# A change to a kernel

A Trainium2 kernel in raw Bass. Each change is traced through the code before it is run; then its result is given, and at the end why.

## The inputs

From the reference program:

~~~python
D_MODEL = 1024
BATCH = 1
SEQ = 256
DEPTH = 2
N_MIXERS = 2
N_CONV_LAYERS = (DEPTH + 1) // 2
N_ATTN_LAYERS = DEPTH // 2
N_HEADS = 16
HEAD_DIM = D_MODEL // N_HEADS
MOBA_BLOCK = 256
MOBA_TOP_K = 3
Q_CHUNK = 64
CONV_WIDTH = 31
D_FF = 4 * D_MODEL
N_MOD = 6
EPS = 1e-6
GRID_W = 64
CTX_LEN = 256
CHUNK = 128
A_WIDTH = 2 * D_MODEL
A_GROUPS = 8
A_GW = A_WIDTH // A_GROUPS
HEAD_DIM_2 = 64
N_HEADS_2 = D_MODEL // HEAD_DIM_2
N_KV_HEADS = N_HEADS_2 // 4
GQA_GROUP = N_HEADS_2 // N_KV_HEADS
B_WIDTH = N_HEADS_2 * HEAD_DIM_2
KV_WIDTH = N_KV_HEADS * HEAD_DIM_2
WINDOW = 128
ATT_BLOCK = 128
BAND = ATT_BLOCK + 2 * WINDOW
ROPE_AXIS_DIM = HEAD_DIM_2 // 2
ROPE_BASE = 10000.0
LN_EPS = 1e-5
NEG_INF = -1e30
_drawn_inputs = setup_inputs
def setup_inputs(seed=0):
    out = dict(first_inputs(seed))
    for name, value in second_inputs(seed + 1).items():
        if name != "x":
            out[name + "_2"] = value
    return out
def setup_inputs(seed=0):
    import zlib
    import numpy as np
    out = dict(_drawn_inputs(seed))
    spreads = {}
    factors = {'conv_b_in': 8.0,
     'conv_dw_b': 7.645,
     'conv_ln_b': 8.0,
     'conv_b_out': 8.0,
     'attn_q_norm_g': 8.0,
     'attn_k_norm_g': 6.382,
     'ctx_2': 8.0,
     'c_ctx_2': 4.108,
     'ada_b_2': 8.0,
     'ln_b_2': 4.027,
     'a_ln_g_2': 8.0,
     'a_ln_b_2': 8.0,
     'a_b_s_2': 8.0,
     'b_w_in_2': 2.703,
     'b_sink_2': 64.0,
     'b_w_out_2': 2.768}
    for name, (base, spread) in spreads.items():
        noise = np.random.default_rng([zlib.crc32(name.encode()), seed]).standard_normal(out[name].shape)
        drawn = base * np.exp(spread * noise) if base else spread * noise
        out[name] = __import__('jax').numpy.asarray(drawn.astype(out[name].dtype))
    for name, factor in factors.items():
        out[name] = (out[name] * factor).astype(out[name].dtype)
    return out
~~~

## The kernel

This version passes the check below. Parts that the changes do not touch are left out, as marked.

~~~python
import math
from contextlib import ExitStack
import numpy as np
import concourse.bass as bass
from concourse import mybir
P = 128
D = 1024
KT = D // P
T = 256
UC = 256
UNIT = KT * UC
RING = 4
SPLITS = 2
PAIRS = 3
HEADS = 16
# ... lines 16 to 18 left out
SHIFTS = 4
STEPS = 8
CHANS = P // SHIFTS
REACH = T + SHIFTS * (STEPS - 1)
DIAGS = 2 * STEPS * SHIFTS
# ... lines 24 to 36 left out
UNITS = []
for j in range(4):
    UNITS += [("conv_a", j), ("conv_g", j)]
CONV_OUT = len(UNITS)
# ... lines 41 to 43 left out
QKV = len(UNITS)
UNITS += [("q", j) for j in range(4)] + [("k", j) for j in range(4)] + [("v", j) for j in range(4)]
WO = len(UNITS)
# ... lines 47 to 57 left out
MIX_B = len(UNITS)
UNITS += [("b_q", j) for j in range(4)] + [("b_z", 0), ("b_z", 1), ("b_k", 0)]
UNITS += [("b_z", 2), ("b_z", 3), ("b_v", 0)]
B_OUT = len(UNITS)
UNITS += [("b_out", j) for j in range(4)]
NW = len(UNITS)
VECTORS = [(block, layer, part) for block, parts in ((1, 6), (2, 3)) for layer in range(2)
           for part in range(parts)]
VEC = {v: i for i, v in enumerate(VECTORS)}
MOD_BEFORE = [0] * NW
# ... lines 68 to 74 stand in the diff
    46, 47, 48, 49, 50, 51, 52, 53,
    55, 56, 62, 64,
# ... lines 77 to 85 left out
WHERE = []
BESIDE = {}
_done = len(FIRST_CHUNKS)
for s in range(NW):
# ... lines 90 to 95 left out
    WHERE.append(len(STREAM))
    STREAM.append(("w", s))
    if two_rows:
        assert len(two_rows) == 1
        BESIDE[s] = len(STREAM)
        STREAM += two_rows
NS = len(STREAM)
EARLY = FIRST_UNITS + 1
PLACES = RING + 2
def place(n):
    return n if n < EARLY else n - EARLY + RING if n < EARLY + 2 else (n - 2) % RING
# ... lines 107 to 114 stand in the diff
def mod_ops(vi):
    block, layer, part = VECTORS[vi]
# ... lines 117 to 121 left out
def consumed(n):
    return n + 1 - FIRST_UNITS
# ... lines 124 to 130 left out
JOINED += [B_OUT, B_OUT + 1, B_OUT + 2]
ON_X = ("w2", "wo", "b_out")
DRAINED = []
ACT_DONE = {}
X_DONE = {}
_n = {"act": 0, "dve": 0, "x": 0, "value": 0, "sum": 0}
for w, u in enumerate(UNITS):
# ... lines 138 to 140 left out
    else:
        _n[who] += 4 * (u[1] % 2) if u[0] == "a_v" else UPDATES.get(u[0], 1)
        ACT_DONE[w], X_DONE[w] = _n["act"], _n["x"]
# ... lines 144 to 155 left out
AHEAD = {MLP0 + 1: 1, QKV + 1: 0, MLP1 + 1: 1, MIX_B + 1: 2}
BEHIND = (WO + 1, B_OUT + 1)
# ... lines 158 to 200 left out
def build(nc, stream, first_in, cols_in, cond_in, const_in, x_in, ctx_in, ws_in, bs_in, out):
    with ExitStack() as ctx:
        def sb(name, shape, dt=F32):
            return ctx.enter_context(nc.sbuf_tensor(name, shape, dt))
        def sem(name):
            return ctx.enter_context(nc.semaphore(name))
# ... lines 207 to 213 left out
        V = sb("V", [P, 8192])
        HT = sb("HT", [P, KT * T])
        cond = sb("cond", [P, 2, D])
# ... lines 217 to 225 left out
        GX = sb("GX", [P, 1024])
# ... lines 227 to 239 left out
        sm = sb("sm", [P, 3, 12])
        prod = ctx.enter_context(nc.psum_tensor("prod", [P, PAIRS, 1024], F32))
# ... lines 242 to 258 left out
        by_head = SM[:, 0, 0:KT * HEADS]
        spread = GX[0:HEADS, :]
        rk = SM[0:HEADS, 0, T:2 * T]
        rq = rows[0:HEADS, 0, :]
# ... lines 263 to 267 left out
        U = V[:, 0:KT * (T + PAD)].rearrange("p (k t) -> p k t", k=KT)
        CV = V[:, 2304:2304 + 2048].rearrange("p (k t) -> p k t", k=KT)
        TS = V[:, 4352:4352 + 2048].rearrange("p (k t) -> p k t", k=KT)
        Q = V[:, 0:2048].rearrange("p (k t) -> p k t", k=KT)
        K1 = V[:, 2048:4096].rearrange("p (k t) -> p k t", k=KT)
        V1 = V[:, 4096:6144].rearrange("p (t c) -> p t c", t=2)
        VA = V[:, :].rearrange("p (t c) -> p t c", t=4)
        K2 = V[:, 2048:3072].rearrange("p (k t) -> p k t", k=2)
        V2 = V[:, 3072:4096].rearrange("p (t c) -> p t c", t=4)
# ... lines 277 to 283 left out
        SZ = V[:, 4096:6144].rearrange("p (k t) -> p k t", k=KT)
        H2 = V[:, 6144:8192].rearrange("p (k t) -> p k t", k=KT)
        H = HT[:, :].rearrange("p (k t) -> p k t", k=KT)
        GU = [HT[:, 0:1024], GX[:, :]]
        TZ = HT[:, 1024:2048]
# ... lines 289 to 293 left out
        cond_2 = V[:, 6144:6144 + 2 * D].rearrange("p (i d) -> p i d", i=2)
        cond_t = V[:, 2304:2304 + 2 * D].rearrange("p (i d) -> p i d", i=2)
# ... lines 296 to 302 stand in the diff
        first_at += [flat[:, D * i:D * (i + 1)] for i in range(2)]
        first_at += [m[:, :, :].rearrange("p a b -> p (a b)") for m in (WS, BS, SM)] + [GX[:, :]]
        cond_row = cond[0:1, 1, :]
# ... lines 306 to 312 stand in the diff
              cond[:, :, :].rearrange("p b n -> p (b n)")[:, 0:3 * 513].rearrange("p (b n) -> p b n", b=3)]
        PT2 = V[:, 6144:8192].rearrange("p (o b n) -> p o b n", o=2, b=2)
# ... lines 315 to 359 left out
        drained = {"act": sem("drained_act"), "dve": sem("drained_dve"), "x": x_updated,
                   "value": sem("drained_values"),
                   "sum": sem("blocks_summed")}
        block_copied = sem("block_copied")
        x_scaled = sem("x_scaled")
        x_restored = sem("x_restored")
        diag_ready = sem("diag_ready")
        shifted_act = sem("shifted_act")
        u_shifted = [sem(f"u_shifted{b}") for b in range(2)]
        conv_summed = sem("conv_summed")
        conv_copied = sem("conv_copied")
        padded = sem("padded")
        gate_sigmoid = sem("gate_sigmoid")
        silu_done = sem("silu_done")
# ... lines 374 to 415 left out
        pair_exp = sem("pair_exp")
        pair_inverse = sem("pair_inverse")
        scaled_dve = sem("scaled_dve")
        scaled_pool = sem("scaled_pool")
        pair_turned = sem("pair_turned")
        pair_copied = sem("pair_copied")
# ... lines 422 to 427 left out
        def pair(w):
            return prod[:, w % PAIRS, :]
        def conv_bank(j):
            if j == 3:
                return tiles(CONV_OUT - 1, T)
            bank = prod[:, 2, 0:2 * T] if j == 2 else misc[:, j, :]
            return bank.rearrange("p (i t) -> p i t", i=2)
        def halves(w):
            if w in AHEAD:
                if AHEAD[w] == 2:
                    return XH[:, :, T:2 * T], XL[:, :, T:2 * T]
                c = UNIT * AHEAD[w]
# ... lines 440 to 443 left out
        def value_bank(c, t):
            if c % 2:
# ... lines 446 to 452 stand in the diff
        def tiles(w, n):
            return pair(w).rearrange("p (i t) -> p i t", i=2)[:, :, 0:n]
        A_OUT_2 = UNITS.index(("a_out", 1, 0))
        @block.sync
        def _(sp):
# ... lines 458 to 471 left out
            for n in range(FIRST_UNITS, NS):
                if EARLY <= n < EARLY + 2:
                    sp.wait_ge(first_dotted, n)
                elif EARLY + 2 <= n < EARLY + 2 + FIRST_UNITS:
                    sp.wait_ge(unit_done, n - EARLY - 1)
                elif n == EARLY + 2 + FIRST_UNITS:
                    sp.wait_ge(unit_consumed, consumed(FIRST_UNITS))
                elif n > EARLY + 2 + FIRST_UNITS:
                    sp.wait_ge(unit_consumed, consumed(n - RING))
                sp.dma_start(places[PLACE[n]], stream[n]).then_inc(slot_loaded[PLACE[n]], 16)
                if n == WHERE[MLP0 + 20]:
                    sp.wait_ge(acts_lo, SET[2])
                    sp.dma_start(cond_2, cond_in[:, 1:3, :]).then_inc(cond_loaded, 16)
                if n == WHERE[MLP1 + RING]:
                    sp.wait_ge(acts_lo, SET[5])
                    sp.dma_start(C[:, :, :], ctx_in).then_inc(ctx_loaded, 16)
                if n == WHERE[MLP0 + 4]:
                    sp.wait_ge(conv_summed, 4)
# ... lines 490 to 508 left out
        def _(act):
            A = nc.scalar.activation
            def split_hi(w):
                n = WHERE[w]
                act.wait_ge(slot_loaded[PLACE[n]], 16 * LOADS[n])
                if w >= FIRST_UNITS + SPLITS:
                    act.wait_ge(unit_done, w - 4 if w in AHEAD else w - SPLITS + 1)
                A(halves(w)[0], places[PLACE[n]].rearrange("p (k c) -> p k c", k=KT),
                  ACT.Copy).then_inc(weight_hi, 1)
# ... lines 518 to 538 left out
                        .then_inc(acts_hi, 1)
            def modulated_hi(m, src, c, which):
# ... lines 541 to 554 stand in the diff
                    A(CV[:, 2 * j + i, :], conv_bank(j)[:, i, :], ACT.Identity,
                      bias=cl("conv_dw_b", 2 * j + i)).then_inc(conv_copied, 1)
            def copy_block(w):
# ... lines 558 to 567 left out
                A(dst, tiles(w, 2 * T)[:, :, T:2 * T], ACT.Copy).then_inc(block_copied, 1)
            def gelu_values(w, places):
                c = UNITS[w][1] // 2
                for n in places:
# ... lines 572 to 576 left out
                    A(VA[:, t, 512 * c:512 * (c + 1)], value_bank(c, t), ACT.Gelu_apprx_tanh)\
                        .then_inc(drained["value"], 1)
            def drain(w):
# ... lines 580 to 585 left out
                elif w in JOINED:
                    act.wait_ge(drained["sum"], DRAINED[w][1])
# ... lines 588 to 592 left out
                if kind == "conv_g":
                    j = u[1]
                    for i in range(2):
                        if j >= 1:
                            act.wait_ge(drained["dve"], DRAINED[w - 2][1])
                        A(EV[:, j % 2, i * T:(i + 1) * T], tiles(w, T)[:, i, :], ACT.Sigmoid,
                          bias=cl("conv_b_in", 8 + 2 * j + i)).then_inc(gate_sigmoid, 1)
                elif kind == "conv_out":
                    j = u[1]
                    act.wait_ge(mod_step, MOD_DONE[2])
                    if j < 2:
                        act.wait_ge(drained["dve"], DRAINED[CONV_OUT - 1][1])
# ... lines 605 to 613 left out
                elif kind == "w1":
# ... lines 615 to 620 left out
                    A(ei, ei if w in JOINED else tiles(w, T), ACT.Relu).then_inc(drained["act"], 1)
                    act.wait_ge(drained["act"], ACT_DONE[w])
                    A(ei, ei, ACT.Square).then_inc(f_sq, 1)
                    act.wait_ge(f_sq, f + 1)
                    A(F_hi[:, u[2] % 2, 2 * u[3]:2 * u[3] + 2, :], ei, ACT.Copy).then_inc(f_hi, 1)
                elif kind in ("q", "k"):
# ... lines 627 to 630 left out
                    A(sq[:, 2 * j:2 * j + 2, :], dst[:, 2 * j:2 * j + 2, :] if w in JOINED else tiles(w, T),
                      ACT.Square).then_inc(drained["act"], 1)
                elif kind == "v":
                    j = u[1]
                    A(V1[:, :, UC * j:UC * (j + 1)],
                      pair(w)[:, 0:2 * UC].rearrange("p (t c) -> p t c", t=2), ACT.Copy)\
                        .then_inc(drained["act"], 1)
# ... lines 638 to 643 left out
                elif kind == "a_u":
# ... lines 645 to 647 left out
                    A(GU[j % 2], pair(w), ACT.Gelu_apprx_tanh).then_inc(drained["act"], 1)
                elif kind == "a_z":
# ... lines 650 to 656 left out
                    A(G_hi[:, 2 * (j % 4):2 * (j % 4) + 2, :], GU[j % 2].rearrange("p (i t) -> p i t", i=2),
                      ACT.Copy).then_inc(g_hi, 1)
                elif kind == "b_k":
                    A(K2[:, :, :], tiles(w, 2 * T), ACT.Copy).then_inc(drained["act"], 1)
                elif kind == "b_v":
                    A(V2[:, :, :], pair(w).rearrange("p (t c) -> p t c", t=4), ACT.Copy)\
                        .then_inc(drained["act"], 1)
                elif kind == "b_q":
                    j = u[1]
                    A(Q[:, 2 * j:2 * j + 2, :], tiles(w, T), ACT.Copy).then_inc(drained["act"], 1)
                elif kind == "b_z":
                    j = u[1]
                    if j >= 2:
                        act.wait_ge(drained["dve"], DRAINED[UNITS.index(("b_z", j - 2))][1])
# ... lines 671 to 687 left out
            def attention_1(a, b):
                for p in range(a, b):
                    if 5 <= p < KT + 5:
                        k = p - 5
                        act.wait_ge(alibi_out, k + 1)
                        A(XH[:, k, 0:T], misc[:, k % 2, 0:T], ACT.Copy).then_inc(acts_hi, 1)
                    def exponents(off):
                        b = p % 3
                        for t, (a, c) in enumerate(((0, P), (P, 3 * P))):
                            i = 2 * off + t
                            act.wait_ge(alibi_max, 4 * p + i + 1)
                            A(S1[off][:, b, a:c], S1[off][:, b, a:c], ACT.Exp,
                              bias=sm[:, b, i:i + 1], scale=-1.0,
                              accum_out=sm[:, b, 4 + i:5 + i]).then_inc(alibi_exp, 1)
                    if p < KT:
                        exponents(0)
                    if 2 <= p < KT + 2:
                        h = p - 2
                        act.wait_ge(alibi_turned, 2 * h + 1)
                        A(PT1[0][:, h % 2, :], prod[:, 1, 0:3 * P], ACT.Copy).then_inc(alibi_copied_act, 1)
                    if p < KT:
                        exponents(1)
                    if p == KT + 2:
                        split_hi(WO + 1)
            def roped_tiles_hi(a, b):
                for n in range(a, b):
# ... lines 714 to 719 stand in the diff
                        roped_tiles_hi(4, 5)
                    if p >= 6 and p % 2 == 0:
# ... lines 722 to 727 stand in the diff
                            act.wait_ge(pair_max, 2 * p + off + 1)
# ... lines 729 to 740 stand in the diff
                if n in (MLP0, QKV, MLP1):
                    i, s, shift = {MLP0: (2, 2, 3), QKV: (3, 3, 6), MLP1: (4, 5, 9)}[n]
# ... lines 743 to 745 left out
                elif n == CONV_OUT:
# ... lines 747 to 750 left out
                    for k in range(KT + 1):
# ... lines 752 to 755 left out
                        if k >= 1:
                            act.wait_ge(silu_done, k)
                            A(XH[:, k - 1, 0:T], TS[:, k - 1, :], ACT.Copy).then_inc(acts_hi, 1)
                elif n == WO:
                    attention_1(2, KT + 5)
                elif n == MIX_A:
                    act.wait_ge(row_sums, 1)
                    act.wait_ge(f_lo, 32)
                    A(RSB, misc[:, :, :].rearrange("p a (b c) -> p (a b) c", c=P), ACT.Copy)\
                        .then_inc(row_copied, 1)
                    act.wait_ge(acts_lo, SET[8])
                    A(X[:, :, :], X[:, :, :], ACT.Copy, scale=ALPHA).then_inc(x_scaled, 1)
                elif n == MIX_B:
# ... lines 769 to 771 left out
                    A(rows[:, 2, :], rs_row(5), ACT.Copy).then_inc(rs_copied, 1)
                elif n == B_OUT:
                    attention_2(2, HEADS + 5)
# ... lines 775 to 777 left out
            A(cond[:, 0, :], pair(2), ACT.Copy).then_inc(cond_ready, 1)
            act.wait_ge(params_loaded, 32)
            A(beta_x[:, :], cl("ln_b_2", 0, 8), ACT.Copy, scale=ALPHA).then_inc(beta_ready, 1)
# ... lines 781 to 785 left out
            for q in range(4):
# ... lines 787 to 792 left out
                A(XH[:, 2 * q:2 * q + 2, 0:T], H[:, 2 * q:2 * q + 2, :], ACT.Copy).then_inc(acts_hi, 2)
            split_hi(FIRST_UNITS)
            for s in range(FIRST_UNITS, NW + 2):
# ... lines 796 to 799 left out
                if s == WO + 1:
                    attention_1(0, 2)
# ... lines 802 to 814 stand in the diff
                if s + 1 in AHEAD:
# ... lines 816 to 820 left out
                if s >= 2 and s - 2 not in JOINED and s - 1 != A_OUT_2 and UNITS[s - 2][0] != "conv_g":
                    drain(s - 2)
# ... lines 823 to 828 stand in the diff
                    act.wait_ge(cond_loaded, 32)
                    A(cond_t, cond_2, ACT.Sigmoid).then_inc(cond_sigmoid, 1)
# ... lines 831 to 846 left out
                if s == CTX_AT + 4:
                    act.wait_ge(acts_lo, SET[7])
                    A(C[:, :, :], C[:, :, :], ACT.Copy, scale=ALPHA).then_inc(x_scaled, 1)
# ... lines 850 to 856 left out
                if s == NW:
# ... lines 858 to 867 left out
        def _(pool):
            scale = nc.gpsimd.tensor_scalar
            def set_sink(p):
                for off in range(2):
                    h = head_of(p // 2, off)
                    scale(S2[off][:, p % 3, 512:513], cl("sink", h), -1.0, None, ALU.mult)\
                        .then_inc(sink_set, 1)
            pool.wait_ge(params_loaded, 32)
            scale(neg_sink[:, :], cl("sink", 0, HEADS), -1.0, None, ALU.mult).then_inc(sink_negated, 1)
# ... lines 877 to 883 stand in the diff
            for p in range(KT):
                pool.wait_ge(alibi_inverse, p + 1)
                for t, (a, c) in enumerate(((0, P), (P, 3 * P))):
                    m = S1[1][:, p % 3, a:c]
                    scale(m, m, sm[:, p % 3, 10 + t:11 + t], None, ALU.mult).then_inc(alibi_scaled_pool, 1)
# ... lines 889 to 892 left out
            for p in range(HEADS):
                pool.wait_ge(pair_inverse, p + 1)
                m = S2[1][:, p % 3, 0:512]
                scale(m, m, sm[:, p % 3, 5:6], None, ALU.mult).then_inc(scaled_pool, 1)
                if p + 3 < HEADS:
                    set_sink(p + 3)
        @block.vector
        def _(dve):
            vec = nc.vector
            stt, ts, tt = vec.scalar_tensor_tensor, vec.tensor_scalar, vec.tensor_tensor
            count = {"x": 0, "mod": 0, "dots": 0}
            def split_lo(w):
                n = WHERE[w]
                hi, lo = halves(w)
                split = w if w in AHEAD else w + 2 if w + 1 in AHEAD else w + 1
                dve.wait_ge(weight_hi, split - FIRST_UNITS)
                ins = tt(lo, places[PLACE[n]].rearrange("p (k c) -> p k c", k=KT),
                         hi.bitcast(F32), ALU.subtract)
                if w in AHEAD:
                    assert WHERE[w] == WHERE[w - 1] + 1
                    ins.then_inc(ahead_split, 1)
                    dve.wait_ge(ahead_split, sorted(AHEAD).index(w) + 1)
                else:
                    ins.then_inc(unit_consumed, 2 if w + 1 in AHEAD else 1)
# ... lines 917 to 920 left out
            def dots(n, pieces=(0, 1)):
                _, vi, quarter = STREAM[n]
                block_no = VECTORS[vi][0]
                dve.wait_ge(slot_loaded[PLACE[n]], 16 * LOADS[n])
                got = dot[:, vi % 2]
                if quarter == 0 and vi >= 2 and 0 in pieces:
                    dve.wait_ge(mod_step, MOD_DONE[vi - 2])
                for i in pieces:
                    k = 2 * quarter + i
                    w = places[PLACE[n]][:, i * D:(i + 1) * D]
                    if block_no == 2:
                        vec.tensor_tensor_reduce(scrap, w, cond[:, 0, :], 1.0, 0.0, ALU.mult, ALU.add,
                                                 got[:, 0, k:k + 1]).then_inc(dot_done, 1)
                        dve.wait_ge(dot_done, count_dots())
                        ins = vec.tensor_tensor_reduce(w, w, cond[:, 1, :], 1.0, 0.0, ALU.mult, ALU.add,
                                                       got[:, 1, k:k + 1])
                    else:
                        ins = vec.tensor_tensor_reduce(w, w, cond[:, 0, :], 1.0, 0.0, ALU.mult, ALU.add,
                                                       got[:, 0, k:k + 1])
                    if i == 1:
                        ins.then_inc(unit_consumed, 1)
                if n == LAST_CHUNK[vi] and 1 in pieces:
                    finish_vector(vi)
# ... lines 944 to 1018 left out
            def centre(n, src):
# ... lines 1020 to 1022 left out
                ts(mu, bank[:, T:2 * T], 1.0 / D, None, ALU.mult).then_inc(mean_ready, 1)
# ... lines 1024 to 1026 left out
            def take_first_mean(n, src, count):
                dve.wait_ge(first_summed, FIRST_INDEX[n] + 1)
                ts(first_mu, misc[:, 0, T:2 * T], 1.0 / (P * FIRST_MEAN[n]), None, ALU.mult).then_inc(mean_ready, 1)
# ... lines 1030 to 1042 left out
            def take_rest_mean(n, src, eps):
# ... lines 1044 to 1051 left out
                ts(token_rs[:, :], misc[:, 0, 0:2], 1.0 / D, eps, ALU.mult, ALU.add).then_inc(var_prep, 1)
                dve.wait_ge(rest_turned, m + 1)
                ts(mean, prod[:, RS_PAIR[n], 0:2], 1.0 / D, None, ALU.mult).then_inc(var_prep, 1)
# ... lines 1055 to 1060 left out
                stt(out=token_rs[:, :], in0=prod[:, RS_PAIR[n], 512:514], scalar=1.0 / D, in1=less,
                    op0=ALU.mult, op1=ALU.add).then_inc(var_prep, 1)
                dve.wait_ge(var_prep, done + 5)
                vec.reciprocal(token_rs[:, :], token_rs[:, :]).then_inc(var_prep, 1)
# ... lines 1065 to 1071 left out
            def variance(n, eps):
# ... lines 1073 to 1078 left out
                ts(var, bank, 1.0 / D, eps, ALU.mult, ALU.add).then_inc(var_prep, 1)
                dve.wait_ge(var_prep, VAR_DONE[n] - 1)
                vec.reciprocal(var, var).then_inc(var_prep, 1)
            def build_blocks(j):
                if j == 0:
                    dve.wait_ge(late_loaded, 32)
# ... lines 1085 to 1091 stand in the diff
            def scale_tile(n, k, src, dst, gain):
                if n in FIRST_MEAN:
# ... lines 1094 to 1110 left out
            def modulate_and_split(s, m, src, c, first, a):
                for k in range(a, a + 3):
                    if k < a + 2:
                        ts(H[:, k, :], src[:, k, :], mod2[:, 1, m, k:k + 1],
# ... lines 1115 to 1120 left out
            def join(w):
# ... lines 1122 to 1127 left out
                tt(dst, tiles(w, T), dst, ALU.add).then_inc(drained["sum"], 1)
            def drain(w, parts=(0, 1)):
# ... lines 1130 to 1135 left out
                if kind == "conv_g":
# ... lines 1137 to 1144 left out
                    ins.then_inc(drained["dve"], 1)
# ... lines 1146 to 1158 left out
                elif kind in ("w2", "wo", "b_out"):
# ... lines 1160 to 1162 left out
                    for i in range(2):
# ... lines 1164 to 1168 left out
                        if w in JOINED:
                            dve.wait_ge(drained["sum"], DRAINED[w][1])
# ... lines 1171 to 1187 left out
                elif kind == "a_v":
# ... lines 1189 to 1192 left out
                    for n, t in enumerate(value_order(c)):
                        dve.wait_ge(drained["value"], 4 * c + n + 1)
# ... lines 1195 to 1227 left out
                elif kind == "b_z":
# ... lines 1229 to 1232 left out
                    tt(SZ[:, 2 * j:2 * j + 2, :], tiles(w, T), ei, ALU.mult)\
                        .then_inc(drained["dve"], 1)
# ... lines 1235 to 1256 left out
            def qk_norm(w):
                if w == QKV + 4:
                    dve.wait_ge(q_sum, 1)
                    ts(rq, misc[0:HEADS, 0, 0:T], 1.0 / DH, EPS, ALU.mult, ALU.add).then_inc(q_prep, 1)
                    dve.wait_ge(q_prep, 1)
                    vec.reciprocal(rq, rq).then_inc(q_prep, 1)
                if w == QKV + 5:
                    dve.wait_ge(q_rstd, 1)
                    ts(rq, rq, slopes, None, ALU.mult).then_inc(q_prep, 1)
# ... lines 1266 to 1272 left out
                if w == QKV + 8:
                    dve.wait_ge(k_sum, 1)
                    ts(rk, misc[0:HEADS, 0, 0:T], 1.0 / DH, EPS, ALU.mult, ALU.add).then_inc(k_prep, 1)
                    dve.wait_ge(k_prep, 1)
                    vec.reciprocal(rk, rk).then_inc(k_prep, 1)
# ... lines 1278 to 1285 left out
            def norm_values():
                dve.wait_ge(v_stats, 16)
                for t in range(4):
                    vec.bn_aggr(mv[:, t, :], bst[:, t, :, :]).then_inc(v_prep, 1)
                dve.wait_ge(v_prep, 4)
                ts(vr[:, :], mv[:, :, 1], LN_EPS, None, ALU.add).then_inc(v_prep, 1)
                dve.wait_ge(v_prep, 5)
                vec.reciprocal(vr[:, :], vr[:, :]).then_inc(v_prep, 1)
# ... lines 1294 to 1297 left out
            def mix_values(j):
# ... lines 1299 to 1312 left out
                dve.wait_ge(drained["act"], ACT_DONE[w])
                g = GU[j % 2]
                tt(g, g, SM[:, :, :].rearrange("p i t -> p (i t)"), ALU.mult).then_inc(g_dve, 1)
            def mix_gates(j, w):
# ... lines 1317 to 1319 left out
                ts(TZ, TZ, 0.5, 0.5, ALU.mult, ALU.add).then_inc(g_dve, 1)
                dve.wait_ge(g_dve, n + 6)
                tt(TZ, pair(w), TZ, ALU.mult).then_inc(drained["dve"], 1)
                dve.wait_ge(drained["dve"], DRAINED[w][1])
# ... lines 1324 to 1329 left out
            def attention_1(a, b):
                dve.wait_ge(params_loaded, 112)
                for p in range(a, b):
                    def maxima(off):
                        b = p % 3
                        slope = 2.0 ** (-8.0 * (2 * p + off + 1) / HEADS)
                        for t, (a, c) in enumerate(((0, P), (P, 3 * P))):
                            i = 2 * off + t
                            vec.tensor_tensor_reduce(
                                S1[off][:, b, a:c], score_pair(p)[:, 512 * off + a:512 * off + c],
                                alibi[:, a:c], -slope, 3.0e38, ALU.add, ALU.min,
                                sm[:, b, i:i + 1]).then_inc(alibi_max, 1)
# ... lines 1342 to 1353 left out
                    if 1 <= p <= KT:
                        e = (p - 1) % 3
                        dve.wait_ge(alibi_exp, 4 * p)
                        vec.reciprocal(sm[:, e, 8:12], sm[:, e, 4:8]).then_inc(alibi_inverse, 1)
                        dve.wait_ge(alibi_inverse, p)
                        for t, (a, c) in enumerate(((0, P), (P, 3 * P))):
                            m = S1[0][:, e, a:c]
                            ts(m, m, sm[:, e, 8 + t:9 + t], None, ALU.mult).then_inc(alibi_scaled_dve, 1)
                    if 2 <= p < KT + 2:
                        h = p - 2
# ... lines 1364 to 1372 stand in the diff
                        if p >= 3:
                            dve.wait_ge(pair_turned, 2 * (p - 3) + 2)
                        for off in range(2):
                            h = head_of(k, off)
                            vec.tensor_tensor_reduce(
# ... lines 1378 to 1390 stand in the diff
                        k = (p - 5) // 2
                        dve.wait_ge(pair_out, 2 * (k + 1))
# ... lines 1393 to 1398 left out
            def boundary(n):
# ... lines 1400 to 1405 left out
                elif n == CONV_OUT:
# ... lines 1407 to 1412 left out
                    dve.wait_ge(conv_summed, 3)
# ... lines 1414 to 1422 left out
                    dve.wait_ge(conv_summed, 4)
# ... lines 1424 to 1446 left out
                elif n == B_OUT:
                    attention_2(2, HEADS + 5)
# ... lines 1449 to 1464 left out
            vec.memset(U[:, :, 0:PAD], 0.0).then_inc(padded, 1)
# ... lines 1466 to 1468 left out
            split_lo(FIRST_UNITS)
            at = FIRST_UNITS
            for s in range(FIRST_UNITS, NW + 2):
# ... lines 1472 to 1476 left out
                if s == WO + 1:
                    attention_1(0, 2)
# ... lines 1479 to 1495 stand in the diff
                    drain(s - 3)
                if s >= 2 and not early and (s - 2 not in JOINED or UNITS[s - 2][0] != "w1"):
                    drain(s - 2)
                if s + 2 in AHEAD:
                    split_lo(s + 2)
                if s in (3, 5, 7):
# ... lines 1502 to 1510 stand in the diff
                if s == MIX_B:
                    add_squares(5, (0, 1))
                if s == NW:
# ... lines 1514 to 1528 left out
                if s > 1 and s - 1 in FIRST_OF_SET:
# ... lines 1530 to 1532 left out
                    if s in BEHIND:
# ... lines 1534 to 1551 left out
        def _(pe):
# ... lines 1553 to 1560 left out
            def token_columns(n):
# ... lines 1562 to 1570 left out
                for b in range(2):
                    ins = column(prod[:, RS_PAIR[n], 0:2], rest, b, True, True)
                ins.then_inc(rest_turned, 1)
                pe.wait_ge(sq_ready, 8 * (n + 1))
                for b in range(2):
                    ins = column(prod[:, RS_PAIR[n], 512:514], H[:, KT - 1, :], b, True, True)
# ... lines 1577 to 1601 left out
            def spread_rstd(n):
                pe.wait_ge(rstd_ready, n + 1)
                for b in range(2):
                    ins = mm(rs_row(n)[:, P * b:P * (b + 1)], token_rs[:, b:b + 1].broadcast_to([P, P]),
                             ident, start=True, stop=True)
                ins.then_inc(rstd_spread, 1)
            def conv(j):
                pe.wait_ge(diag_ready, j + 1)
                pe.wait_ge(u_shifted[j % 2], 16 * len(BY_DMA) * (j // 2 + 1))
                pe.wait_ge(shifted_act, j + 1)
                for i in range(2):
                    for q in range(STEPS):
# ... lines 1614 to 1620 stand in the diff
                ins.then_inc(conv_summed, 1)
            def conv_sums(j):
# ... lines 1623 to 1641 left out
            def unit(w):
                u = UNITS[w]
                kind = u[0]
                pe.wait_ge(unit_consumed, consumed(WHERE[w]))
                if w == FIRST_UNITS:
                    pe.wait_ge(acts_lo, KT)
                if w >= PAIRS and kind != "a_v":
# ... lines 1649 to 1651 left out
                    pe.wait_ge(drained[who], n)
# ... lines 1653 to 1666 left out
                if kind == "a_v":
# ... lines 1668 to 1673 left out
                    for t, k in order:
                        if h == 0 and k == 0:
                            if c >= 2:
                                pe.wait_ge(drained["value"], 4 * (c - 2) + value_order(c - 2).index(t) + 1)
                            elif c == 1 and t >= 2:
                                pe.wait_ge(row_copied, 1)
                            else:
                                who, n = DRAINED[MIX_A - (1 if c else 2 if t >= 2 else 3)]
                                pe.wait_ge(drained[who], n)
# ... lines 1683 to 1730 left out
            def after(w):
                kind = UNITS[w][0]
                if w == QKV + 4:
                    pe.wait_ge(params_loaded, 112)
                    pe.wait_ge(drained["act"], ACT_DONE[QKV + 3])
# ... lines 1736 to 1751 left out
                if w == QKV + 8:
                    pe.wait_ge(drained["act"], ACT_DONE[QKV + 7])
# ... lines 1754 to 1780 left out
                if kind == "b_z":
                    j = UNITS[w][1]
                    pe.wait_ge(drained["act"], ACT_DONE[MIX_B + j])
# ... lines 1784 to 1787 left out
                    if j == 2:
                        pe.wait_ge(drained["act"], ACT_DONE[UNITS.index(("b_k", 0))])
# ... lines 1790 to 1792 left out
            def attention_1(start, end):
                for p in range(start, end):
                    if p < KT:
                        if p % 2 == 0:
                            pe.wait_ge(k_final, p // 2 + 1)
                        if p < 2:
                            pe.wait_ge(drained["act"], ACT_DONE[WO - 3 + p])
# ... lines 1800 to 1808 left out
                    if 2 <= p < KT + 2:
                        h = p - 2
                        if p == 2:
                            pe.wait_ge(drained["act"], ACT_DONE[WO - 1])
                        for off in range(2):
# ... lines 1814 to 1816 left out
                            for c in range(3):
                                o = 512 * off + P * c
                                ins = nc.tensor.transpose(prod[:, 1, o:o + P],
# ... lines 1820 to 1835 left out
            def attention_2(start, end):
                for p in range(start, end):
                    if p < HEADS:
# ... lines 1839 to 1846 stand in the diff
                            pe.wait_ge(roped_lo, 4 if p == 0 else 5)
                        for term in range(3):
# ... lines 1849 to 1852 left out
                                ins = mm(score_pair(p)[:, 512 * off:512 * (off + 1)], q, key,
                                         start=(term == 0), stop=(term == 2))
# ... lines 1855 to 1860 stand in the diff
                                pe.wait_ge(pair_copied, 2 * (h - 1) + off + 1)
                            for c in range(4):
                                o = 512 * off + P * c
                                ins = nc.tensor.transpose(prod[:, 1, o:o + P],
                                                          S2[off][:, h % 3, P * c:P * (c + 1)], ident)
                            ins.then_inc(pair_turned, 1)
                    if p >= 3:
                        h = p - 3
                        k, t = h // 2, h % 2
                        pe.wait_ge(pair_copied, 2 * (h + 1))
                        if k >= 2:
                            pe.wait_ge(o_gated, k - 1)
                        for c in range(4):
                            for off in range(2):
                                g = 2 * (k // 4) + off
                                ins = mm(misc[64 * off:64 * off + DH, k % 2, P * t:P * (t + 1)],
                                         V2[:, c, DH * g:DH * (g + 1)],
                                         PT2[:, off, h % 2, P * c:P * (c + 1)],
                                         start=(c == 0), stop=(c == 3))
                        ins.then_inc(pair_out, 1)
            def boundary(n):
# ... lines 1882 to 1884 left out
                elif n == CONV_OUT:
# ... lines 1886 to 1958 left out
    A = 2 * D
# ... lines 1960 to 2080 left out
~~~

## The check

Each version is built for the chip and then run in the instruction-level simulator with its race detector on. The run must end, and the outputs must be finite and agree with the reference within bounds. A version can fail by a data race, a semaphore race, a deadlock, NaN or inf, wrong values, a read of memory that it has not written, or a refusal by the build. The simulator fills memory that was never written with NaN and refuses most reads of bytes that still belong to an earlier tile.

## Change 1, to the kernel above

~~~diff
--- before.py
+++ after.py
@@ -68,7 +68,7 @@
 FIRST_UNITS = 3
 FIRST_CHUNKS = [(part, q) for q in range(4) for part in (1, 0)]
 for s in (
-    6, 6, 7, 7, 8, 8, 8, 9, 9, 10, 10, 11,
+    6, 6, 7, 7, 8, 8, 8, 8, 8, 9, 10, 11,
     14, 15, 17, 19,
     21, 23, 25, 27, 29, 31, 33, 35,
     37, 39, 41, 42,
@@ -107,8 +107,7 @@
 PLACE = [place(n) for n in range(NS)]
 LOADS = [sum(1 for m in range(n + 1) if PLACE[m] == PLACE[n]) for n in range(NS)]
 LAST_CHUNK = {c[1]: n for n, c in enumerate(STREAM) if c[0] == "mod"}
-BY_DMA = [(a, g) for a in (0, 1) for g in range(SHIFTS)][:8]
-BY_ACT_COPY = [(a, g) for a in range(SHIFTS) for g in range(SHIFTS) if (a, g) not in BY_DMA]
+BY_DMA = [(a, 0) for a in range(SHIFTS)]
 BLOCK_2 = VEC[2, 0, 0]
 COND_2_AT = STREAM.index(("mod", BLOCK_2, 0))
 COND_2_UNIT = STREAM[COND_2_AT - 1][1]
@@ -296,7 +295,7 @@
         scrap = rows[:, 0:2, :].rearrange("p a t -> p (a t)").bitcast(mybir.dt.bfloat16)
         flat = C[:, :, :].rearrange("p k t -> p (k t)")
         DG = [m.rearrange("p (n c) -> p n c", n=DIAGS)
-              for m in (flat, V[:, 4352:4352 + DIAGS * CHANS], HT[:, :], flat)]
+              for m in (flat, V[:, 4352:4352 + DIAGS * CHANS], HT[:, :], V[:, 4352:4352 + DIAGS * CHANS])]
         places = [raw[:, i, :] for i in range(RING)] + [V[:, 2304:4352], V[:, 4352:6400]]
         first_at = [raw[:, RING - 1, D * i:D * (i + 1)] for i in range(2)]
         first_at += [V[:, D * i:D * (i + 1)] for i in range(8)]
@@ -306,7 +305,9 @@
         w8, b8, s8 = [m[:, :, :].rearrange("p a b -> p (a b)") for m in (WS, BS, SM)]
         U4 = [[m[:, c:c + 2 * REACH].rearrange("p (i x) -> p i x", i=2) for m, c in places]
               for places in (((V, 6400), (V, 6400 + 2 * REACH), (V, 6400 + 4 * REACH), (GX, 0)),
-                             ((w8, 0), (b8, 0), (s8, 0), (cond[:, 1, :], 0)))]
+                             ((w8, 0), (b8, 0), (s8, 0), (cond[:, 1, :], 0)),
+                             ((V, 6400), (V, 6400 + 2 * REACH), (V, 6400 + 4 * REACH), (GX, 0)),
+                             ((flat, 0), (flat, 2 * REACH), (flat, 4 * REACH), (cond[:, 1, :], 0)))]
         S1 = [m[:, 0:3 * 384].rearrange("p (b n) -> p b n", b=3) for m in (flat, HT)]
         PT1 = [m[:, 1152:1152 + 2 * 384].rearrange("p (b n) -> p b n", b=2) for m in (flat, HT)]
         S2 = [flat[:, 0:3 * 513].rearrange("p (b n) -> p b n", b=3),
@@ -446,7 +447,7 @@
                 return prod[:, 1, 512 * t:512 * (t + 1)] if t < 2 else misc[:, t - 2, :]
             return prod[:, 2 if t < 2 else 0, 512 * (t % 2):512 * (t % 2 + 1)]
         def shifted(j, a, g):
-            return (U4[j % 2][g][CHANS * a:CHANS * (a + 1), :, :],
+            return (U4[j][g][CHANS * a:CHANS * (a + 1), :, :],
                     U[CHANS * g:CHANS * (g + 1), 2 * j:2 * j + 2, a:a + REACH])
         def score_pair(p):
             return prod[:, 0 if p % 2 else 2, :]
@@ -541,14 +542,16 @@
                 for k in which:
                     A(XH[:, k, c:c + T], src[:, k, :], ACT.Identity, bias=mod2[:, 0, m, k:k + 1],
                       scale=mod2[:, 1, m, k:k + 1]).then_inc(acts_hi, 1)
-            def shift_copies(j):
+            def shift_copies(j, groups=(1, 2, 3)):
                 act.wait_ge(drained["dve"], DRAINED[2 * j + 1][1])
                 if j >= 2:
-                    act.wait_ge(conv_summed, j - 1)
-                for a, g in BY_ACT_COPY:
-                    to, of = shifted(j, a, g)
-                    ins = A(to, of, ACT.Copy)
-                ins.then_inc(shifted_act, 1)
+                    act.wait_ge(conv_summed, 2 if 3 in groups and j == 3 else 1)
+                for g in groups:
+                    for a in range(SHIFTS):
+                        to, of = shifted(j, a, g)
+                        ins = A(to, of, ACT.Copy)
+                if 3 in groups:
+                    ins.then_inc(shifted_act, 1)
             def conv_copy(j):
                 act.wait_ge(conv_summed, j + 1)
                 for i in range(2):
@@ -714,6 +717,11 @@
                     src, hi, _ = ROPED[n]
                     act.wait_ge(roped, 3 * (n + 1))
                     A(hi, src, ACT.Copy).then_inc(roped_hi, 1)
+            def copy_turned(h):
+                for off in range(2):
+                    act.wait_ge(pair_turned, 2 * h + off + 1)
+                    A(PT2[:, off, h % 2, :], prod[:, 1, 512 * off:512 * (off + 1)], ACT.Copy)\
+                        .then_inc(pair_copied, 1)
             def attention_2(a, b):
                 for p in range(a, b):
                     if p == 2:
@@ -722,6 +730,8 @@
                         k = (p - 6) // 2
                         act.wait_ge(o_gated, k + 1)
                         A(XH[:, k, 0:T], H[:, k, :], ACT.Copy).then_inc(acts_hi, 1)
+                    if p == 2:
+                        copy_turned(0)
                     if p < HEADS:
                         b = p % 3
                         for off in range(2):
@@ -729,12 +739,8 @@
                             act.wait_ge(sink_set, 2 * p + off + 1)
                             A(S2[off][:, b, :], S2[off][:, b, :], ACT.Exp, bias=sm[:, b, off:off + 1],
                               scale=-1.0, accum_out=sm[:, b, 2 + off:3 + off]).then_inc(pair_exp, 1)
-                    if 2 <= p < HEADS + 2:
-                        h = p - 2
-                        for off in range(2):
-                            act.wait_ge(pair_turned, 2 * h + off + 1)
-                            A(PT2[:, off, h % 2, :], prod[:, 1, 512 * off:512 * (off + 1)], ACT.Copy)\
-                                .then_inc(pair_copied, 1)
+                    if 3 <= p < HEADS + 2:
+                        copy_turned(p - 2)
                     if p == HEADS + 2:
                         split_hi(B_OUT + 1)
             def boundary(n):
@@ -802,13 +808,13 @@
                 if s == B_OUT + 1:
                     attention_2(0, 2)
                 if s == 7:
-                    shift_copies(1)
+                    shift_copies(1, (1, 2))
                 if s == CONV_OUT + 1:
+                    shift_copies(3, (1, 2))
                     split_hi(CONV_OUT)
-                    split_hi(CONV_OUT + 1)
-                    shift_copies(3)
+                    shift_copies(3, (3,))
                     conv_copy(1)
-                if FIRST_UNITS < s < NW and s not in AHEAD and s not in BEHIND and s not in (CONV_OUT, CONV_OUT + 1):
+                if FIRST_UNITS < s < NW and s not in AHEAD and s not in BEHIND and s != CONV_OUT:
                     split_hi(s)
                 if s + 2 in AHEAD:
                     split_hi(s + 2)
@@ -823,6 +829,7 @@
                 if s == 5:
                     shift_copies(0)
                 if s == 7:
+                    shift_copies(1, (3,))
                     conv_copy(0)
                     shift_copies(2)
                 if s == COND_2_UNIT - 3:
@@ -877,7 +884,7 @@
             for j in range(4):
                 pool.wait_ge(drained["dve"], DRAINED[2 * j + 1][1])
                 if j >= 2:
-                    pool.wait_ge(conv_summed, j - 1)
+                    pool.wait_ge(conv_summed, 1)
                 for a, g in BY_DMA:
                     to, of = shifted(j, a, g)
                     nc.gpsimd.dma_start(to, of).then_inc(u_shifted[j % 2], 16)
@@ -1085,7 +1092,7 @@
                 if j == 1:
                     dve.wait_ge(unit_consumed, consumed(EARLY + 1))
                 if j == 3:
-                    dve.wait_ge(conv_summed, 1)
+                    dve.wait_ge(conv_summed, 2)
                 taps = cl("conv_dw", DIAGS * j, DIAGS)
                 tt(DG[j], block_mask.unsqueeze(1).broadcast_to([P, DIAGS, CHANS]),
                    taps.unsqueeze(2).broadcast_to([P, DIAGS, CHANS]), ALU.mult).then_inc(diag_ready, 1)
@@ -1364,9 +1371,18 @@
                         dve.wait_ge(alibi_turned, 2 * h + 2)
                         vec.tensor_copy(PT1[1][:, h % 2, :], prod[:, 1, 512:512 + 3 * P])\
                             .then_inc(alibi_copied_dve, 1)
+            def scale_even(p):
+                e = (p - 1) % 3
+                dve.wait_ge(pair_exp, 2 * p)
+                vec.reciprocal(sm[:, e, 4:6], sm[:, e, 2:4]).then_inc(pair_inverse, 1)
+                dve.wait_ge(pair_inverse, p)
+                m = S2[0][:, e, 0:512]
+                ts(m, m, sm[:, e, 4:5], None, ALU.mult).then_inc(scaled_dve, 1)
             def attention_2(a, b):
                 dve.wait_ge(sink_negated, 1)
                 for p in range(a, b):
+                    if p == 2:
+                        scale_even(2)
                     if p < HEADS:
                         k, t, b = p // 2, p % 2, p % 3
                         dve.wait_ge(pair_scored, p + 1)
@@ -1378,13 +1394,8 @@
                                 S2[off][:, b, 0:512], score_pair(p)[:, 512 * off:512 * (off + 1)],
                                 window[:, t, :], -SCALE, neg_sink[:, h:h + 1], ALU.add, ALU.min,
                                 sm[:, b, off:off + 1]).then_inc(pair_max, 1)
-                    if 1 <= p <= HEADS:
-                        e = (p - 1) % 3
-                        dve.wait_ge(pair_exp, 2 * p)
-                        vec.reciprocal(sm[:, e, 4:6], sm[:, e, 2:4]).then_inc(pair_inverse, 1)
-                        dve.wait_ge(pair_inverse, p)
-                        m = S2[0][:, e, 0:512]
-                        ts(m, m, sm[:, e, 4:5], None, ALU.mult).then_inc(scaled_dve, 1)
+                    if 1 <= p <= HEADS and p != 2:
+                        scale_even(p)
                     if p == 2:
                         roped_tiles_lo(4, 5)
                     if p >= 5 and p % 2 == 1:
@@ -1479,17 +1490,20 @@
                 if s == B_OUT + 1:
                     attention_2(0, 2)
                 if s == CONV_OUT + 1:
+                    dots(at)
+                    at += 2
                     build_blocks(3)
                     split_lo(CONV_OUT)
                 if s < NW:
-                    while at < WHERE[s]:
+                    while at < WHERE[s] - (s == CONV_OUT):
                         dots(at)
                         at += 1
                     if s in BESIDE:
                         dots(BESIDE[s], (0,))
                     if s > FIRST_UNITS and s not in AHEAD and s not in BEHIND and s != CONV_OUT:
                         split_lo(s)
-                    at += 2 if s in BESIDE else 1
+                    if s != CONV_OUT:
+                        at += 2 if s in BESIDE else 1
                 if s - 2 in JOINED:
                     join(s - 2)
                 if s - 3 in JOINED and UNITS[s - 3][0] == "w1":
@@ -1502,9 +1516,6 @@
                     build_blocks((s - 3) // 2)
                 if s in BESIDE:
                     dots(BESIDE[s], (1,))
-                if s == CONV_OUT + 1:
-                    dots(at)
-                    at += 1
                 if s == COND_2_UNIT - 1:
                     dve.wait_ge(mod_step, MOD_DONE[BLOCK_2 - 1])
                     silu_cond(2, cond[:, :, :], cond_2, cond_t)
@@ -1614,7 +1625,7 @@
                         for g in range(SHIFTS):
                             ins = mm(conv_bank(j)[CHANS * g:CHANS * (g + 1), i, :],
                                      DG[j][:, SHIFTS * (STEPS * i + q) + g, :],
-                                     U4[j % 2][g][:, i, SHIFTS * q:SHIFTS * q + T],
+                                     U4[j][g][:, i, SHIFTS * q:SHIFTS * q + T],
                                      start=(q == 0), stop=(q == STEPS - 1), skip_group_check=True)
                     if j == 3 and i == 0:
                         ins.then_inc(conv_half, 1)
@@ -1839,8 +1850,6 @@
                         k, t = p // 2, p % 2
                         if p < 2:
                             pe.wait_ge(drained["dve"], DRAINED[B_OUT - 3 + p][1])
-                        if p == 2:
-                            pe.wait_ge(drained["act"], ACT_DONE[B_OUT - 1])
                         if p >= 2:
                             pe.wait_ge(pair_max, 2 * (p - 2) + 2)
                         if p in (0, 2 * (KT - 2)):
@@ -1855,6 +1864,8 @@
                         ins.then_inc(pair_scored, 1)
                     if 2 <= p < HEADS + 2:
                         h = p - 2
+                        if h == 0:
+                            pe.wait_ge(drained["act"], ACT_DONE[B_OUT - 1])
                         for off in range(2):
                             pe.wait_ge(scaled_pool if off else scaled_dve, h + 1)
                             if h >= 1:
~~~

### Trace

1. The diff, hunk by hunk.
 - Stream list: two mod chunks move from units 9 and 10 to unit 8.
 - `BY_DMA` becomes the four pairs (a, 0); `BY_ACT_COPY` is deleted.
 - `DG[3]` moves from `flat` to V 4352..6400.
 - `U4` grows to four sets: set 2 repeats set 0, set 3 uses `flat` and `cond[:,1,:]`. `shifted` and `conv` index it by j.
 - `shift_copies` takes groups; calls for j=1 and j=3 are split.
 - `copy_turned(0)` moves ahead of the exponents of p=2 on ScalarE.
 - `split_hi(CONV_OUT + 1)` returns to the ordinary path.
 - Pool's DMA wait for j>=2 becomes `conv_summed, 1`.
 - `build_blocks(3)` waits for 2 instead of 1.
 - `scale_even(2)` moves ahead of the maxima of p=2.
 - The `dots` around CONV_OUT are reordered.
 - PE's wait for `ACT_DONE[B_OUT - 1]` moves to the first transpose.

2. Sizes. REACH = 256 + 4*7 = 284, so one group takes 568 columns. Three groups from 6400 end at 8104, within 8192. In `flat` they end at 1704, within 2048. DIAGS*CHANS = 64*32 = 2048, so DG[3] fills 4352..6400. U ends near 2304, below all of these. Bounds hold.

3. Is each shifted copy made once? DMA covers group 0 for a = 0..3. ScalarE covers groups 1, 2 and 3 for all a. That is 16 pairs. `u_shifted` needs 16*4 = 64 for j=0,1 and 128 for j=2,3, matching four DMAs per j. `shifted_act` rises only with group 3, once per j, in order 0, 1, 2, 3. The totals close.

4. Is a buffer overwritten while conv reads it? Set 2 replaces set 0, and both writers wait for `conv_summed` 1, so conv(0) is done. Set 3 in `flat` replaces DG[0], read by conv(0); the wait of 1 suffices. Its group 3 replaces U4[1][3] in `cond[:,1,:]`; `2 if 3 in groups and j == 3` waits for conv(1). DG[3] replaces DG[1]; `dve.wait_ge(conv_summed, 2)` covers it. Data hazards of the rotation close on printed lines.

5. Does DG[3] meet TS, which is the same V range? `silu_done` and its XH copies come in the CONV_OUT boundary, where the printed DVE lines wait for `conv_summed` 3 and later 4. The lines writing TS are left out. A normalisation over all channels needs conv(3)'s output first, so the printed structure gives no early TS write.

6. Could the j=3 DMAs satisfy a wait meant for j=1? Both use `u_shifted[1]`. Conv(1) waits for 16*4*(0+1) = 64. Before the change Pool waited for `conv_summed` 2 at j=3, so conv(1) had already passed its wait. Now Pool waits for `DRAINED[7]` and `conv_summed` 1 only. Conv(0) waits on `u_shifted[0]`, so its completion says nothing about the j=1 DMAs.

7. A run by hand: Pool issues four DMAs for j=1, four for j=2 after conv(0), then four for j=3. If one j=1 DMA is late, 48 increments from j=1 plus 16 from j=3 make 64. Conv(1)'s wait then passes without the fourth copy. The Trainium skill, on DMA, says that completion is not FIFO per issuing engine and that in-flight DMAs sharing a semaphore can satisfy a wait early. Queue order does not close this.

8. Does the drain of unit 7 order it? It would if PE issued conv(1) before unit 7. The PE loop is left out. ScalarE now finishes shifts for j=1 at the end of s=7, after the ordinary `split_hi(7)`, and copies conv(1) out at s=9. That pattern fits conv(1) after unit 7. `build_blocks(3)` waits for conv(1) on DVE at s=9; it would order the DMAs only if `drain(7)` came behind it.

9. Does `drain(7)` come behind it? ScalarE at s=9 calls `shift_copies(3, (1, 2))`, which waits for `DRAINED[7]`, then `split_hi(8)`. DVE at s=9 runs `build_blocks(3)`, then `split_lo(8)`, which waits for weight_hi 9-3 = 6, given by `split_hi(8)`. A later `drain(7)` would deadlock. The flag `early` in the `drain(s - 2)` condition points to a drain ahead of both, so no deadlock but also no order from `build_blocks(3)`. The semaphore question stays open to the fault.

10. Dots at CONV_OUT. At s=8 the loop stops at WHERE[8]-1 and `at` stays there. At s=9 `dots(at)` takes WHERE[8]-1, `at += 2` reaches WHERE[8]+1, then `split_lo(8)`. Stream order is kept. `split_hi(9)` follows `split_hi(8)` through the ordinary condition, so weight counts keep their meaning.

11. Attention. `scale_even(2)` needs `pair_exp` 4, given by p=0 and 1 in `attention_2(0, 2)`. `copy_turned(0)` needs the transposes of h=0, which need `scaled_dve` 1 and Pool's first scale, both available. PE's scoring of p=2 needs `pair_max` 4 from p=0 and 1. No cycle appears. The moved PE wait guards b_v's drain: scores of p=2 use prod 2, while B_OUT-1 maps to prod 1 by the p<2 pattern, used first by the transpose. The wait still stands before it.

12. Weighing: buffer reuse, counts and attention order close. What remains is `u_shifted[1]`, whose j=3 increments lost their order after conv(1)'s wait. The forecast is a semaphore race, with uncertainty because the PE placement of conv(1) is left out. If conv(1) precedes unit 7, the drain wait closes it and the version should pass.

Verdict before the run: it fails with a semaphore race (chance of passing: 42 in 100).

### Result

The version failed with a semaphore race.

~~~text
SemaphoreRace: Pool (I-2211) increments semaphore 175:u_shifted1 from 64 to 80 and is not ordered after PE (I-5058)'s wait for it >= 64, which can be met by Pool (I-2199) (incremented it to 16), Pool (I-2200) (incremented it to 32), Pool (I-2201) (incremented it to 48), Pool (I-2202) (incremented it to 64) and also by Pool (I-2200) (incremented it to 32), Pool (I-2201) (incremented it to 48), Pool (I-2202) (incremented it to 64) and this update: on hardware the wait may pass after either.
~~~

## Trying a fix

Step 7 found it. PE I-5058 is conv(1)'s wait for `u_shifted1` >= 64; Pool I-2199 to I-2202 are the four j=1 DMAs, and I-2211 is the first j=3 DMA. Pool must wait for the earlier 64 before reissuing, which needs no return to `conv_summed` 2.

~~~diff
--- before.py
+++ after.py
@@ -886,4 +886,5 @@
                 if j >= 2:
                     pool.wait_ge(conv_summed, 1)
+                    pool.wait_ge(u_shifted[j % 2], 16 * len(BY_DMA) * (j // 2))
                 for a, g in BY_DMA:
                     to, of = shifted(j, a, g)
~~~

Pool now issues the j=3 DMAs only after all four j=1 increments, so they are ordered after everything conv(1)'s wait counted; j=2 gains the same wait on `u_shifted[0]`. The counts stay 64 and 128, and the awaited DMAs are already issued, so no cycle appears. The main risk is a fault hidden so far, such as a left-out line that writes TS over DG[3] before conv(3) ends. A pass is the likelier result. Chance of passing: 69 in 100.

The patched version passed the check.

The run confirms the cure in the simulator; the patched version was not run on a chip. Pool's j=3 DMAs now come after the four increments that conv(1)'s wait counted. The patch gives up the overlap of the j=1 and j=3 DMAs and may hold Pool at its wait. At j=2 the new wait adds nothing, since `conv_summed` 1 already implies those DMAs landed. The forecast's TS risk was a guess at left-out lines.

## Why change 1 failed

An increment that could stand in for one that a wait for at least a count counted is safe only when it is ordered after that wait or after the increments it counted. The message shows this rule. Before the change, `conv_summed` 2 ordered the j=3 DMAs after conv(1)'s wait. By the Trainium skill's DMA page a chip could be harmed too, with conv(1) reading a group 0 copy that has not fully landed. Not run on a chip.

The trace in hindsight. The forecast was right, and steps 6 and 7 decided it. Step 11 is false in one place: "PE's scoring of p=2 needs `pair_max` 4 from p=0 and 1". The code has `2 * (p - 2) + 2`, which is 2 at p=2, met by p=0 alone.

Steps 8 and 9 rested on the left-out PE loop and the unseen flag `early`. The result settles their doubt: no path through `drained["dve"]` or `build_blocks(3)` orders the j=3 increment after conv(1)'s wait. Step 5 also rested on left-out TS lines. The patched version keeps those lines and passes the check.

To carry over. When a change weakens the wait ahead of DMAs that reuse a semaphore, check that every earlier wait on that semaphore has already passed, or that the increments it counts have all arrived, before the new DMAs are issued. A wait that protects the reused buffers may no longer protect the reused count.
